# Transformer block: HGRN and retention heads, output projection, gated convolutional FFN

A Trainium2 kernel in Tile, and a series of changes to it. Each change is traced through the code, then its result is given.

The kernel runs four HGRN heads and four retention heads over 2048 tokens in four groups of 512, then an output projection, a second norm and an FFN with a convolution. Most large products use F16 high and low halves, three matmuls each in `mm3`, accumulating in the PSUM tags "pj" and "tu". For each step `s` a sweep of one group is woven by `weave` with the projection of the next group, while `tick` emits weight loads and, one tick later, the work on what was loaded. Each head's output is normalised per token, transposed and stored in `self.mixd` in DRAM, from which the output projection takes it. Tile places every semaphore and hands out slots per tag, so the order of first writes and the last readers of each tile decide what can wait on what.

## The inputs

The reference program's inputs, by name, type and shape:

~~~text
x: float32 [1, 2048, 1024]
c: float32 [1, 1024]
ctx: float32 [1, 256, 1024]
c_ctx: float32 [1024]
w_mod: float32 [1, 1024, 6144]
b_mod: float32 [1, 6144]
norm1_g: float32 [1, 1024]
w_in: float32 [1, 1024, 4608]
hgrn_lb: float32 [2, 2, 512]
hgrn_norm_g: float32 [1, 512]
ret_decay: float32 [1, 2, 4]
ret_norm_g: float32 [1, 512]
w_out: float32 [1, 1024, 1024]
norm2_g: float32 [1, 1024]
w_up: float32 [1, 1024, 5632]
conv_w: float32 [1, 3, 2816]
conv_b: float32 [1, 2816]
w_down: float32 [1, 2816, 1024]
final_g: float32 [1024]
~~~

## The kernel

This version passes the check below. Parts that the changes do not touch are left out, as marked.

~~~python
from contextlib import ExitStack
from itertools import chain
import numpy as np
import concourse.bass as bass
import concourse.tile as tile
from concourse import mybir
F32 = mybir.dt.float32
F16 = mybir.dt.float16
BF16 = mybir.dt.bfloat16
I32 = mybir.dt.int32
U8 = mybir.dt.uint8
AF = mybir.ActivationFunctionType
ALU = mybir.AluOpType
PSUM = bass.MemoryType.PSUM
P = 128
SEQ = 2048
D = 1024
KT = D // P
G = 512
NG = SEQ // G
CT = 256
NH = 4
FF = 2816
NF = FF // P
NJ = NF // 2
NIN = 4608
EPS = 1e-6
WR = 2
KL = 3
B = 32
LEVELS = (1, 2, 4, 8, 16, 32, 64)
V_N1, V_N2, V_LB, V_HN, V_RN, V_BM = 0, 8, 16, 32, 36, 40
NV = 88
KEPT = ("K0", "K1", "Q0", "Q1", "FG", "KTt", "ou0")
BANKS = dict(pj=3, sc=2, tu=3)
BUFS = dict(z=14, vg=7, q=4, wr=2, xs=3, Kl=KL, A=2, gate=NG + 1)
H = G // 2
RING = 10
SEQUENCE = 0, 1, 5, 6, 4, 3, 2
def view(t, off, dims):
    return bass.AP(t.tensor, t.offset + off, [t.ap[0]] + dims)
class Kern:
    def __init__(self, ctx, tc, I, out, dbg=None):
        self.ctx, self.tc, self.nc, self.I, self.out = ctx, tc, tc.nc, I, out
        self.dbg = dbg or {}
        self.mixp = {}
        self.nkq, self.todo, self.loaded = 0, [], []
    def dump(self, name, ap):
        if name in self.dbg:
            self.nc.sync.dma_start(self.dbg[name], ap)
    def rstd(self, pool, ssq, n, count):
        nc = self.nc
        v, y, t = (self.wp.tile([P, 4], F32, tag=f"rs_{a}", bufs=1 + (a == "y"), name="rs_" + a)[:, :n] for a in "vyt")
        nc.gpsimd.tensor_scalar(v, ssq, 1.0 / count, EPS, ALU.mult, ALU.add)
        nc.gpsimd.tensor_tensor(y, v, self.mhalf[:, :n], ALU.pow)
        nc.gpsimd.tensor_tensor(t, y, y, ALU.mult)
        nc.gpsimd.tensor_tensor(t, t, v, ALU.mult)
        nc.gpsimd.tensor_scalar(t, t, -0.5, 1.5, ALU.mult, ALU.add)
        nc.gpsimd.tensor_tensor(y, y, t, ALU.mult)
        return y
    def ps(self, tag, shape, name):
        return self.psum.tile(shape, F32, tag=tag, bufs=BANKS[tag], name=name)
    def mm3(self, ps, lhs, rhs, start, stop):
        mm = self.nc.tensor.matmul
        mm(ps, lhs(0), rhs(0), start=start, stop=False, skip_group_check=True)
        mm(ps, lhs(0), rhs(1), start=False, stop=False, skip_group_check=True)
        mm(ps, lhs(1), rhs(0), start=False, stop=stop, skip_group_check=True)
    def pow2(self, pool, src, n, name):
        nc = self.nc
        t = self.wp.tile([P, n], F32, tag="p2t", bufs=2, name="p2t")
        i = pool.tile([P, n], F32, tag=name + "i", bufs=1, name="p2i")
        s = pool.tile([P, n], F32, tag=name + "s", bufs=2, name="p2s")
# ... lines 73 to 79 left out
    def allsum(self, cols, tag="tu"):
        o = self.ps(tag, [P, 1], "allsum")
        n = cols.shape[-1]
        for i in range(n):
            self.nc.tensor.matmul(o, self.onesq, cols[:, i:i + 1], start=i == 0, stop=i == n - 1, skip_group_check=True)
        return o
    def allmax(self, col, tag="tu"):
        row = self.ps(tag, [1, P], "row")
        self.nc.tensor.matmul(row, col, self.ident, start=True, stop=True, skip_group_check=True)
        m = self.wp.tile([1, 1], F32, tag="allmax", bufs=2, name="allmax")
        self.nc.vector.tensor_reduce(m, row, mybir.AxisListType.X, ALU.max)
        o = self.ps(tag, [P, 1], "allmax")
        self.nc.tensor.matmul(o, view(self.ones[0:1], 0, [[0, P]]), m, start=True, stop=True, skip_group_check=True)
        return o
    def setup(self):
        nc, tc, ctx, I = self.nc, self.tc, self.ctx, self.I
        self.psum = ctx.enter_context(tc.tile_pool(name="psum", bufs=1, space=PSUM))
        self.cp = cp = ctx.enter_context(tc.tile_pool(name="const", bufs=1))
        self.wp = ctx.enter_context(tc.tile_pool(name="weights", bufs=1))
        self.kp = ctx.enter_context(tc.tile_pool(name="kept", bufs=1))
        dp = ctx.enter_context(tc.tile_pool(name="dram", bufs=1, space=bass.MemoryType.DRAM))
        self.mixd = [dp.tile([P, SEQ], F32, name=f"mixd{k}") for k in range(KT)]
        self.x1d = [dp.tile([P, D], F32, name=f"x1d{i}") for i in range(SEQ // P)]
        self.actd = [[dp.tile([P, NJ, 2, G], F16, name=f"actd{m}{t}") for t in range(2)] for m in range(7)]
        self.wdd = {m: dp.tile([P, NJ, G], F32, name=f"wdd{m}") for m in (3, 4, 5, 6)}
        self.mixctx = ExitStack()
        self.mp = self.mixctx.enter_context(tc.tile_pool(name="mix", bufs=1))
        self.ep = ep = self.mixctx.enter_context(tc.tile_pool(name="early", bufs=1, side="right"))
        self.hxd = [[dp.tile([P, 4, 2, H], F16, name=f"hxd{g}{m}") for m in range(7)] for g in range(NG)]
        self.hc = [ep.tile([P, 4, 2, P], F16, name=f"hc{m}") for m in range(7)]
        self.X = {}
        self.ident = cp.tile([P, P], F32, name="ident")
        self.masks = ep.tile([P, 5 * B], U8, name="masks")
        self.mhalf = cp.tile([P, 4], F32, name="mhalf")
        nc.gpsimd.memset(self.mhalf, -0.5)
        self.ones = cp.tile([P, 1], F32, name="ones")
        nc.gpsimd.memset(self.ones, 1.0)
        self.onesq = view(self.ones, 0, [[0, P]])
        self.dqx = cp.tile([P, 2], F32, name="dqx")
        self.xx = cp.tile([P, 1], F32, name="xx")
        self.sv = cp.tile([P, NV], F32, name="sv")
        self.cw = cp.tile([P, 4 * NF], F32, name="cw")
        self.modT = cp.tile([P, 2, 48], F32, name="modT")
        self.ssqB = cp.tile([P, NH, NG], F32, name="ssqB")
        self.lb = ep.tile([P, 2, NH], F32, name="lb")
        self.omlb = ep.tile([P, 2, NH], F32, name="omlb")
        self.silc = ep.tile([P, KT], F32, name="silc")
        self.silb = self.mp.tile([P, KT, B], F32, tag="Tb", bufs=1, name="silb")
        nc.vector.memset(self.silb, 0.0)
        self.sel = ep.tile([P, 2], F32, name="sel")
        mp = self.mp
        sc = mp.tile([2 * KT, P], F32, tag="Kl", bufs=KL, name="s_c")
# ... lines 132 to 137 left out
        s2 = mp.tile([NV, P], F32, tag="Kl", bufs=KL, name="s2")
# ... lines 139 to 145 left out
        s1 = mp.tile([4 * NF, P], F32, tag="Kl", bufs=KL, name="s1")
# ... lines 147 to 157 left out
    def small_vectors(self):
# ... lines 159 to 166 left out
        mf = self.mp.tile([P, 5 * B], F32, tag="Kl", bufs=KL, name="mf")
        nc.gpsimd.dma_start(mf, self.I["masks"])
        nc.vector.tensor_copy(self.masks, mf)
    def lower_bounds(self):
# ... lines 171 to 173 left out
        tmp = self.mp.tile([P, 24], F32, tag="Tb", bufs=1, name="tmp")
# ... lines 175 to 184 left out
    def mod_rows(self, rows, nr, j4):
        nc = self.nc
        if nr == 2:
            rs = self.mp.tile([P, 512], F32, tag="Kl", bufs=KL, name="modrow")
            nc.scalar.copy(rs, rows)
            rows = rs
        ps = self.ps("tu", [P, 4, 2], "modt_ps")
        for j in range(4):
            sel = self.sel if nr == 2 else self.ones
            nc.tensor.matmul(ps[:, j, :nr], rows[:, j * P:(j + 1) * P], sel, start=True, stop=True, skip_group_check=True)
        o = self.modT[:, :nr, 4 * j4:4 * j4 + 4].rearrange("p d j -> p j d")
        bm = view(self.sv, V_BM + 4 * j4, [[1, 4], [0, nr]])
        nc.vector.tensor_tensor(o, ps[:, :, :nr], bm, ALU.add)
    def mod_loads(self):
        nc = self.nc
        wsrc = self.I["w_mod"][0].rearrange("(k p) n -> p k n", p=P)
        self.wm = []
        for j4, places in ((2, ("hx",) * 4), (3, ("hx",) * 4), (0, KEPT[:4]), (1, ("FG", "KTt", "ou0", "ou1"))):
            for k, tag in zip(range(0, KT, 2), places):
                w = self.slot_tile([P, 2, 512], F32, tag, "wm")
                nc.sync.dma_start(w, wsrc[:, k:k + 2, 512 * j4:512 * j4 + 512])
                self.wm += [(j4, k + i, w[:, i]) for i in range(2)]
            if j4 == 3:
                place = [h.rearrange("p k a t -> p (k a t)").bitcast(F32) for h in self.hc]
                place.append(self.slot_tile([P, G], F32, "qs", "x3"))
                self.x3 = self.load_rows(NG - 1, place)
            if j4 in (3, 1):
                self.items0[0 if j4 == 3 else 4][0]()
    def mod_first(self):
        nc = self.nc
        for j4, k, w in self.wm:
            if k == 0:
                ps = self.ps("sc", [P, 512], "mod_ps")
            q = k % 4 * B
            nc.tensor.matmul(ps[q:q + B], self.silb[:, k], w, start=k < 4, stop=k >= 4, skip_group_check=True)
            if k == KT - 1:
                if j4 == 2:
                    self.small_vectors()
                self.mod_rows(ps, 2, j4)
    def mod_later(self, j4):
        nc = self.nc
        wsrc = self.I["w_mod"][0].rearrange("(k p) n -> p k n", p=P)
        st = {}
        def item(k0):
            def load():
                st[k0] = w = [self.slot_tile([P, 512], F32, "q", "wm") for _ in range(2)]
                for kk in range(2):
                    nc.sync.dma_start(w[kk], wsrc[:, k0 + kk, 512 * j4:512 * j4 + 512])
            def comp():
                if k0 == 0:
                    st["acc"] = self.slot_tile([P, 512], F32, "FG", "macc")
                acc, w = st["acc"], st[k0]
                for kk in range(2):
                    c = self.silc[:, k0 + kk:k0 + kk + 1]
                    if k0 + kk == 0:
                        nc.vector.tensor_scalar(acc, w[kk], c, None, ALU.mult)
                    else:
                        nc.vector.scalar_tensor_tensor(acc, w[kk], c, acc, ALU.mult, ALU.add)
                if k0 + 2 == KT:
                    self.mod_rows(acc, 1, j4)
            return load, comp
        return [item(k0) for k0 in range(0, KT, 2)]
    def tick(self, n=2):
        for comp in self.loaded:
            comp()
        now, self.todo = self.todo[:n], self.todo[n:]
        for load, _ in now:
            if load:
                load()
        self.loaded = [c for _, c in now]
    def slot_tile(self, shape, dt, tag, name):
        if tag == "hx":
            return self.ep.tile(shape, dt, tag=tag, bufs=RING, name=name)
        pool = self.wp if tag in ("z", "vg", "q", "wr") else self.kp if tag in KEPT else self.fp if tag[0] in "xy" else self.mp
        return pool.tile(shape, dt, tag=tag, bufs=BUFS.get(tag, 1), name=name)
    def modulation(self, cpool, pool, gain, sc, sh, dqcol, room=1.0):
# ... lines 261 to 263 left out
        A = cpool.tile(shp, F32, name=f"A{dqcol}")
        B = cpool.tile(shp, F32, name=f"B{dqcol}")
        U = pool.tile(shp, F32, tag="ra", bufs=4, name="modu")
        nc.vector.tensor_scalar(U, sc, 1.0, None, ALU.add)
        nc.vector.tensor_tensor(U, U, gain, ALU.mult)
        j = pool.tile(shp, F32, tag="ra", bufs=4, name="modj")
        q = pool.tile([P, 2], F32, tag="wdq", bufs=4, name="modq")
        ax = mybir.AxisListType.XY if len(shp) == 3 else mybir.AxisListType.X
        for i, (v, n) in enumerate(((U, 2.0 * D), (sh, 2.0))):
            nc.vector.scalar_tensor_tensor(j, v, n * room ** 2, v, ALU.mult, ALU.mult)
            nc.vector.tensor_reduce(q[:, i:i + 1], j, ax, ALU.add)
        if dqcol:
            sb = pool.tile([P, 1], F32, tag="edge", bufs=2, name="sumb")
# ... lines 277 to 286 left out
    def load_rows(self, g, place):
        src = self.I["ctx"][0] if g is None else self.I["x"][0, g * G:(g + 1) * G]
        xn = [place[2 * i:2 * i + 2] for i in range(len(place) // 2)]
        for i, x in enumerate(xn):
            for h in range(2):
                self.nc.sync.dma_start(x[h], src[i * P:(i + 1) * P, h * 512:h * 512 + 512])
        return xn
    def norm_rows(self, g, xn):
        nc = self.nc
        nt = len(xn)
        if g == NG - 1:
            self.junk = self.mp.tile([P, 512], F16, tag="qf3", bufs=1, name="junk")
        sq = self.mp.tile([P, 4, 2], F32, tag="sq8", bufs=2, name="sq8")
# ... lines 300 to 305 left out
        ssq = self.mp.tile([P, 4], F32, tag="ssq", bufs=2, name="ssq")
# ... lines 307 to 315 left out
    def transposed(self, xn, k, bank):
        tp = self.ps(bank, [P, G], "tp")
        for i, x in enumerate(xn):
            self.nc.tensor.transpose(tp[:, i * P:(i + 1) * P], x[k // 4][:, k % 4 * P:(k % 4 + 1) * P], self.ident)
        return tp[:, :len(xn) * P]
    def first_blocks(self, g, xn, places, bank, early=0):
# ... lines 322 to 324 left out
        X = self.hc if g is None else [None] * 7
        if g is not None:
            self.X[g] = X
        def pair(m, k, v, eng):
            if X[m] is None:
                X[m] = self.slot_tile([P, 4, 2, H], F16, "hx", "hx")
            nc.scalar.copy(X[m][:, k, 0], v)
            eng.tensor_tensor(X[m][:, k, 1], v, X[m][:, k, 0], ALU.subtract)
            if k == 3 and g is not None:
                nc.sync.dma_start(self.hxd[g][m], X[m])
        sub = lambda o, x, y: nc.vector.tensor_tensor(o, x, y, ALU.subtract)
        b = []
        for k in range(4):
            for r in range(2):
# ... lines 339 to 342 left out
                A, B = (v[:, which, kk:kk + 1] for v in (A, B))
# ... lines 344 to 373 left out
        def piece(tag, size, i, st):
            if not st:
                st.append(self.slot_tile([P, size], F32, tag, name))
            return st[0][:, i * G // parts:(i + 1) * G // parts]
# ... lines 378 to 383 left out
    def with_blocks(self, proj, blocks):
        for j in range(18):
            next(proj)
            if j in (5, 6, 7, 8, 9) or j > 11:
                next(blocks, None)
            yield
        yield from chain(proj, blocks)
    def features(self, h, g, ms=SEQUENCE):
        if g in self.X:
            return self.X.pop(g)
        X = [None] * 7
        for m in ms:
            X[m] = self.slot_tile([P, 4, 2, H], F16, "hx", "hx")
            self.nc.sync.dma_start(X[m], self.hxd[g][m])
        return X
# ... lines 399 to 418 left out
    def unit(self, mm, shape, banks, temps, evac, lin=(None, None), first=False):
# ... lines 420 to 454 left out
        def kept(o, ps, f):
            if lin[f] is None:
                nc.scalar.copy(o, ps)
            else:
                nc.scalar.activation(o, ps, AF.Copy, scale=lin[f])
# ... lines 460 to 484 left out
    def whole(self, c, s):
        if s is None:
            return c
        self.nc.vector.tensor_tensor(s, c, s, ALU.add)
        return s
    def scaled(self, o, c, s, dq):
        if s is None:
            self.nc.scalar.activation(o, c, AF.Copy, scale=dq)
        else:
            self.nc.vector.scalar_tensor_tensor(o, c, dq, s, ALU.mult, ALU.add)
    def head_unit(self, mm, shape, evac, lin=(None, None), first=False):
        n = int(np.prod(shape[1:]))
        ct = self.mp.tile([P, 2, H], F32, tag="ct", bufs=2, name="ct")
        cb = self.mp.tile([P, H], F32, tag="cb", bufs=2, name="cb")
        temps = [ct[:, 0, :n], ct[:, 1, :n], cb[:, :n]]
        if len(shape) == 3:
            temps = [v.rearrange("p (c t) -> p c t", t=P) for v in temps]
        return self.unit(mm, shape, ("pj", "pj"), temps, evac, lin, first)
    def fm(self, W, X, n):
        def mm(ps, m, start, stop=True, w=None):
            w = W[m if w is None else w]
            for k in range(4):
                self.mm3(ps, lambda q: w[:, q, k], lambda q: X[m][:, k, q], start and k == 0, stop and k == 3)
        return mm, [P, n]
    def tm(self, W, X, n):
        def mm(ps, m, start, stop=True, w=None):
            w = W[m if w is None else w]
            for i in range(n // P):
                for k in range(4):
                    self.mm3(ps[:, i], lambda q: X[m][:, k, q, i * P:(i + 1) * P], lambda q: w[:, q, k],
                             start and i == 0 and k == 0, stop and i == n // P - 1 and k == 3)
        return mm, [P, n // P, P]
    def single(self, mm, shape, dq, out):
        nc = self.nc
        n = int(np.prod(shape[1:]))
        s = self.mp.tile([P, H], F32, tag="cb", bufs=2, name="cs")[:, :n]
        if len(shape) == 3:
            s = s.rearrange("p (c t) -> p c t", t=P)
        pa = self.ps("pj", shape, "pa")
        mm(pa, 0, True)
        nc.scalar.activation(s, pa, AF.Copy, scale=dq)
        yield
        pb = self.ps("pj", shape, "pb")
        mm(pb, 4, True, False, 0)
        yield
        mm(pb, 2, False, True, 1)
        nc.vector.scalar_tensor_tensor(out(1), pb, dq, s, ALU.mult, ALU.add)
        yield
        mm(pa, 1, False)
        nc.scalar.activation(out(0), pa, AF.Copy, scale=dq)
        yield
    def pair_blocks(self, raws, W, s, neg):
        nc = self.nc
        def emit(m, v):
            sc = neg if m == 3 else s
            nc.scalar.activation(W[m][:, 0], v, AF.Copy, scale=sc)
            nc.vector.scalar_tensor_tensor(W[m][:, 1], v, sc, W[m][:, 0], ALU.mult, ALU.subtract)
        blocks = [r[:, 4 * c:4 * c + 4] for r in raws for c in range(2)]
        yield from self.left_blocks(blocks, emit, nc.gpsimd.tensor_tensor)
    def scales(self, ssq, dqx, tag, bank="tu"):
        nc, kp = self.nc, self.kp
        s, i = self.pow2(self.wp, self.allsum(ssq, bank), 1, "w")
        neg = kp.tile([P, 1], F32, tag="neg", bufs=2, name="neg")
        nc.vector.tensor_scalar(neg, s, -1.0, None, ALU.mult)
        dq = kp.tile([P, 1], F32, tag=tag, bufs=2, name="dq")
# ... lines 550 to 554 left out
    def head_weights(self, h):
# ... lines 556 to 565 left out
        for nm, tag, cols in want:
            raws, st = [], {}
            def load(cols=cols, raws=raws, tag="ou2" if h == 0 and nm == "q" else "wr"):
                for c in cols:
                    raws.append(self.slot_tile([P, KT, P], F32, tag, "raw"))
                    nc.sync.dma_start(raws[-1], src[:, :, c:c + P])
            def start(nm=nm, tag=tag, raws=raws, st=st):
                n = len(raws)
                w = [self.slot_tile([P, 2, 4, P], F16, tag, "w_" + nm) for _ in range(7 if n == 2 else 2)]
                ssq = self.kp.tile([P, n], F32, tag=f"ssqw{n}", bufs=2, name="ssqw")
# ... lines 576 to 589 left out
            def more(st=st):
                next(st["steps"], None)
                next(st["steps"], None)
# ... lines 593 to 596 left out
    def kq_tiles(self):
        self.nkq = 1 - self.nkq
        return [self.slot_tile([P, 2, G], F32, f"{a}{self.nkq}", a) for a in "KQ"]
# ... lines 600 to 602 left out
        def evac(d, half, c, s):
            nc.scalar.activation(FG[:, d, half * n // 2:(half + 1) * n // 2], self.whole(c, s), AF.Sigmoid, scale=dq)
# ... lines 605 to 608 left out
    def totals(self, T, T2):
        tv = T.rearrange("p d (b two) -> p d b two", two=2)
        self.nc.vector.tensor_tensor(T2, tv[:, :, :, 0], tv[:, :, :, 1], ALU.mult)
        return T2
    def hg_context(self, pool, h, W, st):
        nc = self.nc
        n = CT
        FG = self.slot_tile([P, 2 * 2 * CT], F32, "KTt", "cFG")
        T = FG[:, :2 * n].rearrange("p (d t) -> p d t", d=2)
        yield from self.decay_gates(T, self.hc, h, n, W)
        KK = pool.tile([P, 2, n], F32, tag="A", bufs=2, name="cKK")
        nc.vector.tensor_scalar(KK, T, -1.0, 1.0, ALU.mult, ALU.add)
        w, dq = W["vg"]
        V = pool.tile([P, 2, P], F32, tag="Kl", bufs=KL, name="cV")
        yield from self.single(*self.tm(w, self.hc, P), dq, lambda half: V[:, half:half + 1])
        Tc = pool.tile([P, 2, 2], F32, tag="T128", bufs=2, name="cT128")
        o = 2 * n
        for lv in LEVELS:
# ... lines 627 to 631 left out
            T = self.totals(T, Tc if lv == 64 else FG[:, o:o + n // lv].rearrange("p (d t) -> p d t", d=2))
# ... lines 633 to 638 left out
        KTt = pool.tile([P, 2, 2, P], F32, tag="Kl", bufs=KL, name="cKT")
# ... lines 640 to 647 left out
    def context_states(self, pool, st, up, dec):
        nc = self.nc
        for d, order in ((0, (0, 1)), (1, (1, 0))):
            s0 = pool.tile([P, P], F32, tag=f"S{d}", bufs=3 - d, name="cs0")
            s1 = pool.tile([P, P], F32, tag=f"S{d}", bufs=3 - d, name="cs1")
# ... lines 653 to 655 left out
    def gate_tile(self):
        return self.mp.tile([P, G], F32, tag="gate", bufs=NG + 1, name="gate")
    def hg_proj(self, pool, h, g, W, pr, cur, first=False):
        nc = self.nc
        X = self.features(h, g)
        FG = self.slot_tile([P, 2, G], F32, "FG", "FG")
        yield from self.decay_gates(FG, X, h, G, W, first)
        qs = pool.tile([P, G], F32, tag="qs", bufs=1, name="qs")
        w, dq = W["q"]
        yield from self.single(*self.fm(w, X, H), dq, lambda half: qs[:, half * H:(half + 1) * H])
        K, Q = self.kq_tiles()
# ... lines 667 to 669 left out
        ks = pool.tile([P, G], F32, tag="Kl", bufs=KL, name="ks")
        nc.gpsimd.tensor_tensor(ks, K[:, 0], K[:, 1], ALU.add)
        V = pool.tile([P, 4, P], F32, tag="V", bufs=2, name="V")
        gate = self.gate_tile().rearrange("p (c t) -> p c t", t=P)
        w, dq = W["vg"]
        def evac(f, half, c, s):
            cs = slice(2 * half, 2 * half + 2)
            if f:
                nc.scalar.activation(gate[:, cs], self.whole(c, s), AF.Sigmoid, scale=dq)
            else:
                self.scaled(V[:, cs], c, s, dq)
        yield from self.head_unit(*self.tm(w, X, H), evac, (dq, None), first)
        pr.update(FG=FG, K=K, Q=Q, qs=qs, ks=ks, V=V, gate=gate)
    def hg_sweep1(self, pool, h, g, slot, pr, st):
        nc = self.nc
        FG, K, Q, qs, ks, V, gate = (pr[n] for n in ("FG", "K", "Q", "qs", "ks", "V", "gate"))
        A = pool.tile([P, 4, P], F32, tag="A", bufs=2, name="A")
        Ad = pool.tile([P, 4, B], F32, tag="Ad", bufs=1, name="Ad")
# ... lines 688 to 693 left out
        T = FG
        T128 = pool.tile([P, 2, 4], F32, tag=f"T128_{slot}", bufs=1, name="T128")
        for li, lv in enumerate(LEVELS):
            nb = G // (2 * lv)
            near = 2 * lv <= B
            if near:
                Kl = pool.tile([P, G], F32, tag="Kl", bufs=KL, name="Kl")
# ... lines 701 to 715 left out
            T = self.totals(T, T128 if lv == 64 else
                            pool.tile([P, 2, nb], F32, tag="Ta" if lv in (1, 4, 16) else "Tb", bufs=1, name="T2"))
# ... lines 718 to 740 left out
        nc.scalar.copy(Uf, uf)
        nc.scalar.copy(qf, Q[:, 1])
        ub = self.ps("tu", [P, 4, P], "ub")
        for c in range(4):
# ... lines 745 to 748 left out
        for i, c in enumerate((3, 2, 1, 0)):
            nc.tensor.matmul(op[:, c], A[:, c], V[:, c], start=(i == 0), stop=False, skip_group_check=True)
            nc.tensor.matmul(op[:, c], Q[:, 0, c * P:(c + 1) * P], Sb, start=False, stop=(i == 3), skip_group_check=True)
            S2 = KTt[:, 0, c] if c else pool.tile([P, P], F32, tag="S1", bufs=2, name="Sb")
# ... lines 753 to 757 left out
        nc.scalar.copy(opart, op)
        st["grp"][g] = dict(qf=qf, Uf=Uf, T128=T128, op=opart, gate=gate)
    def slot_tiles(self, slot):
        return (self.slot_tile([P, 2, G], F32, f"ou{slot}", "ou"),
                self.mp.tile([P, G], F32, tag=f"qf{slot}", bufs=1, name="qf"))
    def fwd_state(self, pool, st, r, tag):
        nc = self.nc
        o2 = self.ps("tu", [P, 4, P], "o2")
        Sf = st["Sf"]
        for c in range(4):
            nc.tensor.matmul(o2[:, c], r["qf"][:, c * P:(c + 1) * P], Sf, start=True, stop=True, skip_group_check=True)
            S2 = r["Uf"][:, c] if c < 3 else pool.tile([P, P], F32, tag="S0", bufs=3, name="Sf")
            nc.vector.scalar_tensor_tensor(S2, Sf, r["T128"][:, 0, c:c + 1], r["Uf"][:, c], ALU.mult, ALU.add)
            Sf = S2
        st["Sf"] = Sf
        return o2
    def head_out(self, pool, o, scr):
        nc = self.nc
        ssq = pool.tile([P, 4], F32, tag="ossq", bufs=2, name="ossq")
        for c in range(4):
            nc.scalar.activation(scr, o[:, c], AF.Square, accum_out=ssq[:, c:c + 1])
        return self.rstd(pool, ssq, 4, P)
    def head_transpose(self, o):
        nc = self.nc
        tp = self.ps("tu", [P, 4, P], "otp")
        for c in range(4):
            nc.tensor.transpose(tp[:, c], o[:, c], self.ident)
        return tp
    def hg_sweep2(self, pool, h, g, st):
# ... lines 787 to 792 left out
        r["rs"] = self.head_out(pool, o, r["qf"][:, :P])
    def hg_sweep2b(self, pool, h, g, st):
        nc = self.nc
        r = st["grp"][g]
        nc.vector.tensor_tensor(r["op"], r["op"], view(r["rs"], 0, [[1, 4], [0, P]]), ALU.mult)
        tp = self.head_transpose(r["op"])
        m = r["qf"] if h < NH - 1 else pool.tile([P, G], F32, tag="Kl", bufs=KL, name="m")
        nc.scalar.copy(m, tp.rearrange("p c t -> p (c t)"))
        nc.sync.dma_start(self.mixd[h][:, g * G:(g + 1) * G], m)
    def weave(self, main, filler, n_main, n_fill):
        done = 0
        for j, _ in enumerate(main):
            while filler is not None and done * n_main < (j + 1) * n_fill:
                done += 1
                if next(filler, self) is self:
                    filler = None
        for _ in filler or ():
            pass
    def step(self, h, i, W, cur, prev, pr):
# ... lines 812 to 817 left out
        else:
            main = iter(())
        if prev is not None:
            (self.hg_sweep2 if hgp else self.ret_sweep2)(pool, (h - 1) % NH, i, prev)
        for j in range(3):
            next(main, None)
            yield
            if i == 0 and j == (1 if hg else 0) and h < 2 * NH:
                yield from (self.hg_context if hg else self.ret_context)(pool, h % NH, W, cur)
        if h or i:
            self.tick(self.n_tick)
        if prev is not None:
            (self.hg_sweep2b if hgp else self.ret_sweep2b)(pool, (h - 1) % NH, i, prev)
        yield from main
        if h or i:
            self.tick(self.n_tick)
    def heads(self):
        nc, pool = self.nc, self.mp
        W, items = self.W0, self.items0
        self.mod_first()
        items[5][0]()
        place = [self.gate_tile() for _ in range(4)]
        xc = self.load_rows(None, place)
        self.norm_rows(NG - 1, self.x3)
        for _, comp in items[:4]:
            comp()
        self.lower_bounds()
        self.mod1 = self.modulation(self.ep, pool, view(self.sv, V_N1, [[0, 2], [1, 8]]), self.modT[:, :, 8:16],
                                    self.modT[:, :, 0:8], 0, 1.3)
        ftags = "Kl", "Kl", "qf0", "qf1", "K0", "Q0"
        for _ in self.first_blocks(NG - 1, self.x3, self.places(ftags, "ftmp"), "pj", 1):
            pass
        for _, comp in items[4:]:
            comp()
        for w, dq in W.values():
            nc.vector.tensor_tensor(dq, dq, self.dqx[:, 0:1], ALU.mult)
        prev, items = None, []
        cur = dict(grp={}, sg={})
        pr = {}
        first = self.hg_proj(pool, 0, NG - 1, W, pr, cur, True)
        zq = ("z",) * 7 + ("q",)
        rows = lambda g, tags: self.norm_rows(g, self.load_rows(g, [p() for p in self.places(tags, f"x{g}")]))
        x2 = rows(2, zq)
        for _ in self.with_blocks(first, self.first_blocks(2, x2, self.places(ftags, "ftmp"), "tu")):
            pass
        Wn = W
        for s in range(4 * 2 * NH):
            h, i = divmod(s, NG)
            hn, inn = divmod(s + 1, NG)
            if i == 0:
                if h < 2 * NH - 1:
                    Wn, items = self.head_weights(h + 1)
                    n = -(-len(items) // 6)
                    if NH <= h < 2 * NH - 1:
                        mods = [it for c in ((4, 5, 6), (7, 8, 9), (10, 11))[h - NH] for it in self.mod_later(c)]
                        pairs = [items[k:k + 2] for k in range(0, len(items), 2)]
                        none = [(None, lambda: None)] * 2
                        items = []
                        while pairs or mods:
                            items += (pairs.pop(0) if pairs else none) + (mods[:2] or none)
                            mods = mods[2:]
                        n = 4
                    self.todo += items
                else:
                    items = self.out_weights()
                    self.todo += items[:5]
                    n = 1
                self.n_tick = n
            if i == NG - 1:
                while self.todo or self.loaded:
                    self.tick(4)
                if h == 2 * NH - 1:
                    self.todo += items[5:]
            blocks = None
            if s == 0:
# ... lines 893 to 899 left out
            prn = {}
            nxt = cur if inn else dict(grp={}, sg={})
            if hn < 2 * NH:
                filler = (self.hg_proj if hn < NH else self.ret_proj)(pool, hn % NH, NG - 1 - inn, Wn if inn == 0 else W, prn, nxt, *((True,) if blocks else ()))
# ... lines 904 to 916 left out
    def ret_consts(self):
# ... lines 918 to 920 left out
        tmp = self.mp.tile([P, 44], F32, tag="Tb", bufs=1, name="tmp")
# ... lines 922 to 936 left out
        self.Dm = cp.tile([P, NH, P], F32, name="Dm")
        self.qd = cp.tile([P, 2, NH], F32, name="qd")
        self.kd = cp.tile([P, 2, NH], F32, name="kd")
        self.cd = cp.tile([P, 2, NH], F32, name="cd")
        nc.scalar.activation(self.cd, lg.rearrange("p (d h) -> p d h", d=2), AF.Exp, scale=float(P))
        ramp = self.mp.tile([P, 4, P], F32, tag="Kl", bufs=KL, name="ramp")
# ... lines 943 to 945 left out
        e = self.mp.tile([P, 2, P], F32, tag="Kl", bufs=KL, name="re")
# ... lines 947 to 972 left out
    def ret_context(self, pool, h, W, st):
        nc = self.nc
        t = pool.tile([P, 2 * CT], F32, tag="qs", bufs=1, name="rckv")
# ... lines 976 to 980 left out
        (up,) = yield from self.ret_increments(h, kT, V, pool.tile([P, 2, 2, P], F32, tag="Kl", bufs=KL, name="rcK"))
        self.context_states(pool, st, lambda d, c: up[:, c, d], lambda d, c: self.cd[:, d, h:h + 1])
        yield
    def silu_bound(self, h, g, gate):
        junk = self.mp.tile([P, G], F16, tag="cb", bufs=2, name="junk")
        self.nc.scalar.activation(junk, gate.rearrange("p c t -> p (c t)"), AF.Square, accum_out=self.ssqB[:, h, g:g + 1])
    def ret_gate(self, h, g, W, cur):
        nc = self.nc
        w, dq = W["g"]
        X = self.features(NH + h, g, (0, 4, 2, 1))
# ... lines 991 to 994 left out
    def ret_proj(self, pool, h, g, W, pr, cur):
        nc = self.nc
        X = self.features(NH + h, g)
        qk, pt = self.kq_tiles()
        cos = pool.tile([P, G], F32, tag="Ta", bufs=1, name="cos")
        sin = pool.tile([P, G], F32, tag="Kl", bufs=KL, name="sin")
        for i, r in enumerate((cos, sin)):
            nc.sync.dma_start(r, self.I["rope"][:, i, g * G:(g + 1) * G])
        w, dq = W["z"]
        if "dqk" not in W:
            W["dqk"] = self.kp.tile([P, 1], F32, tag="dqk", bufs=2, name="dqk")
            nc.vector.tensor_scalar(W["dqk"], dq, P ** -0.5, None, ALU.mult)
        def kq(f, half, c, s):
            self.scaled(qk[:, 1 - f, half * H:(half + 1) * H], c, s, dq if f else W["dqk"])
        yield from self.head_unit(*self.fm(w, X, H), kq, (W["dqk"], dq))
        for b in range(4):
            nc.scalar.dma_start(pt[32 * b:32 * b + 32], qk[32 * (b ^ 1):32 * (b ^ 1) + 32])
        V = pool.tile([P, 4, P], F32, tag="V", bufs=2, name="rV")
        if h < NH - 1:
            w, dqv = W["vg"]
            gate = self.gate_tile().rearrange("p (c t) -> p c t", t=P)
            def vg(f, half, c, s):
                cs = slice(2 * half, 2 * half + 2)
                if f:
                    c = self.whole(c, s)
                    nc.scalar.activation(gate[:, cs], c, AF.Silu, scale=dqv)
                else:
                    self.scaled(V[:, cs], c, s, dqv)
            yield from self.head_unit(*self.tm(w, X, H), vg, (dqv, None))
            self.silu_bound(h, g, gate)
            cur["sg"][g] = gate
        else:
            w, dqv = W["v"]
            yield from self.single(*self.tm(w, X, H), dqv, lambda half: V[:, 2 * half:2 * half + 2])
        for t, r, eng in ((qk, cos, nc.vector), (pt, sin, nc.gpsimd)):
            eng.tensor_tensor(t, t, view(r, 0, [[0, 2], [1, G]]), ALU.mult)
        nc.vector.tensor_tensor(qk, qk, pt, ALU.add)
        pr.update(qk=qk, V=V)
    def ret_sweep1(self, pool, h, g, slot, pr, st):
        nc = self.nc
        qk, V = pr["qk"], pr["V"]
        sc = self.ps("sc", [P, 4, P], "rsc")
        for c in range(4):
            cs = slice(c * P, (c + 1) * P)
            nc.tensor.matmul(sc[:, c], qk[:, 1, cs], qk[:, 0, cs], start=True, stop=True, skip_group_check=True)
        A = pool.tile([P, 4, P], F32, tag="A", bufs=2, name="rA")
        nc.vector.tensor_tensor(A, sc, view(self.Dm, h * P, [[0, 4], [1, P]]), ALU.mult)
        yield
        Kt = self.slot_tile([P, 2, 4, P], F32, "KTt", "Kt")
        ups = yield from self.ret_increments(h, qk[:, 1], V, Kt)
        ou, qf = self.slot_tiles(slot)
        nc.scalar.copy(qf, qk[:, 0])
        Uf = ou[:, 1].rearrange("p (c t) -> p c t", t=P)
        for i in range(2):
            nc.scalar.copy(Uf[:, 2 * i:2 * i + 2], ups[i][:, :, 0])
        op = self.ps("sc", [P, 4, P], "rop")
        for c in range(4):
            nc.tensor.matmul(op[:, c], A[:, c], V[:, c], start=True, stop=True, skip_group_check=True)
        opart = ou[:, 0].rearrange("p (c t) -> p c t", t=P)
        nc.scalar.copy(opart, op)
        yield
        ob = self.ps("sc", [P, 4, P], "rob")
        Sb = st["Sb"]
        for c in (3, 2, 1, 0):
            nc.tensor.matmul(ob[:, c], qk[:, 0, c * P:(c + 1) * P], Sb, start=True, stop=True, skip_group_check=True)
            S2 = Kt[:, 0, c] if c else pool.tile([P, P], F32, tag="S1", bufs=2, name="rSb")
            nc.vector.scalar_tensor_tensor(S2, Sb, self.cd[:, 1, h:h + 1], ups[c // 2][:, c % 2, 1], ALU.mult, ALU.add)
            Sb = S2
            yield
        st["Sb"] = Sb
        nc.vector.scalar_tensor_tensor(opart, ob, self.qd[:, 1, h:h + 1], opart, ALU.mult, ALU.add)
        st["grp"][g] = dict(qf=qf, Uf=Uf, T128=view(self.cd, h, [[NH, 2], [0, 4]]), op=opart)
    def ret_sweep2(self, pool, h, g, st):
        nc = self.nc
        r = st["grp"][g]
        o2 = self.fwd_state(pool, st, r, "S0")
        o = r["op"]
        nc.vector.scalar_tensor_tensor(o, o2, self.qd[:, 0, h:h + 1], o, ALU.mult, ALU.add)
        r["rs"] = self.head_out(pool, o, r["qf"][:, :P])
    def ret_sweep2b(self, pool, h, g, st):
        nc = self.nc
        r = st["grp"][g]
        for c in range(4):
            nc.vector.scalar_tensor_tensor(r["op"][:, c], r["op"][:, c], r["rs"][:, c:c + 1], st["sg"][g][:, c], ALU.mult, ALU.mult)
        tp = self.head_transpose(r["op"])
        m = pool.tile([P, G], F32, tag="Kl", bufs=KL, name="m")
        nc.scalar.copy(m, tp.rearrange("p c t -> p (c t)"))
        nc.sync.dma_start(self.mixd[4 + h][:, g * G:(g + 1) * G], m)
    def broadcast_cols(self, dtile, dst, j0):
        nc = self.nc
        for half in range(2):
            ps = self.ps("tu", [P, 4, P], "bc")
            for j in range(4):
                d = dtile(j)
                nc.vector.tensor_scalar(d, self.ident, self.modT[:, 0, j0 + 4 * half + j:j0 + 4 * half + j + 1], None, ALU.mult)
                nc.tensor.matmul(ps[:, j], view(self.ones, 0, [[0, P]]), d, start=True, stop=True, skip_group_check=True)
            nc.scalar.copy(dst[:, half * 512:half * 512 + 512], ps.rearrange("p j t -> p (j t)"))
    def out_weights(self):
        nc, I = self.nc, self.I
        self.so = self.cp.tile([P, 2, KT], F32, name="so")
        self.q8 = self.cp.tile([P, KT], F32, name="q8")
        self.wo = [None] * KT
        gain = lambda k: self.sv[:, V_HN + k:V_HN + k + 1]
        raws = {}
        def item(k):
            def load():
                raws[k] = self.wp.tile([P, D], F32, tag="wr", bufs=WR, name="wor")
                nc.sync.dma_start(raws[k], I["w_out"][0, k * P:(k + 1) * P])
            def comp():
                if k == 0:
                    self.g1b = self.slot_tile([P, D], F32, "FG", "g1b")
                    dg = self.mp.tile([P, 2, P], F32, tag="Tb", bufs=1, name="diag")
                    self.broadcast_cols(lambda j: dg[:, j % 2], self.g1b, 16)
                w = self.wo[k] = [self.slot_tile([P, 2, 512], F16, "q" if 2 * k + half < 4 else "z", "wo") for half in range(2)]
                raw = raws[k]
                nc.vector.tensor_tensor(raw, raw, self.g1b, ALU.mult)
                q = self.q8[:, k:k + 1]
                nc.scalar.activation(w[1].rearrange("p a n -> p (a n)"), raw, AF.Square, scale=gain(k), accum_out=q)
                s, i = self.pow2(self.wp, self.allsum(q), 1, "w")
                nc.vector.tensor_copy(self.so[:, 0, k:k + 1], s)
                nc.vector.tensor_copy(self.so[:, 1, k:k + 1], i)
                rk = self.wp.tile([P, 1], F32, tag="rk", bufs=2, name="rk")
                nc.vector.tensor_tensor(rk, s, gain(k), ALU.mult)
                for half in range(2):
                    v = raw[:, half * 512:half * 512 + 512]
                    nc.scalar.activation(w[half][:, 0], v, AF.Copy, scale=rk)
                    nc.vector.scalar_tensor_tensor(w[half][:, 1], v, rk, w[half][:, 0], ALU.mult, ALU.subtract)
            return load, comp
        return [item(k) for k in range(KT)]
    def mixed_pairs(self, g):
        nc, pool = self.nc, self.kp
        q = pool.tile([P, 1], F32, tag="edge", bufs=2, name="q1")
# ... lines 1127 to 1129 left out
        mm = pool.tile([P, 2], F32, tag="tap", bufs=2, name="mm")
# ... lines 1131 to 1133 left out
        smk = pool.tile([P, KT], F32, tag="ra", bufs=4, name="smk")
# ... lines 1135 to 1145 left out
        for k0 in range(0, KT, 2):
            f = self.wp.tile([P, 2, G], F32, tag="wr", bufs=WR, name="mxf")
# ... lines 1148 to 1153 left out
    def x1_tiles(self, g):
        o = []
        for t in (("FG", "KTt", "ou0", "y6"), ("y11", "y12"), ("y13", "K0", "K1"), ("Q0", "Q1", "FG", "KTt"))[g]:
            n = 2 if t in ("y11", "y12", "y13") else 1
            w = self.slot_tile([P, n, D], F32, t, "x1")
            o += [w[:, i] for i in range(n)]
        return o
    def out_product(self, g):
# ... lines 1162 to 1164 left out
        for i in range(4):
# ... lines 1166 to 1168 left out
            ssq = self.kp.tile([P, 2], F32, tag="ssq", bufs=2, name="ssq2")
# ... lines 1170 to 1180 left out
    def modulated(self, f, k, xn):
        A2, B2, _ = self.mod2
        self.nc.scalar.activation(f, self.transposed(xn, k, "sc"), AF.Identity, bias=B2[:, k:k + 1], scale=A2[:, k:k + 1])
    def feat_pair(self, x, v, eng):
        self.nc.scalar.copy(x[:, 0], v)
        eng.tensor_tensor(x[:, 1], v, x[:, 0], ALU.subtract)
    def second_norm_a(self, t, xa):
        place = (2, 4, 0, 3, 1, 5, 6) if t == 0 else (11, 12, 9, 8, 10, 7, 13)
        X = self.feats[t] = [None] * 7
# ... lines 1190 to 1198 left out
    def second_norm_b(self, t, xb):
        nc = self.nc
        X = self.feats[t]
# ... lines 1202 to 1244 left out
    def work(self, n):
        while n and self.bg:
            if next(self.bg[0], self) is self:
                self.bg.pop(0)
            else:
                n -= 1
    def ffn_setup(self):
        nc, cp = self.nc, self.cp
        self.onesb = cp.tile([P, 1], BF16, name="onesb")
# ... lines 1254 to 1268 left out
    def up_weights(self, j, ty):
# ... lines 1270 to 1277 left out
        W = [self.slot_tile([P, 2, 4, P], F16, "z", "w7") for _ in range(7)]
        ssq = kp.tile([P, 2], F32, tag="ssqw2", bufs=2, name="ssqw")
# ... lines 1280 to 1288 left out
        if ty == 0:
            tap = kp.tile([P, 2, 3], F32, tag="taps", bufs=2, name="taps")
            nc.vector.tensor_scalar(tap, view(self.cw, j, [[NJ, 2], [NF, 3]]), dq, None, ALU.mult)
            row = kp.tile([P, 2], F32, tag="row", bufs=2, name="row")
# ... lines 1293 to 1296 left out
        else:
            row = self.rows.pop(j)
            q = kp.tile([P, 2], F32, tag="wdq", bufs=4, name="q")
# ... lines 1300 to 1338 left out
    def gate_evac(self, j, t, act, ends):
# ... lines 1340 to 1342 left out
        def evac(f, half, c, s):
# ... lines 1344 to 1350 left out
            if not ends[f]:
                ends[f][4] = self.kp.tile([P, 4, 2], F32, tag=f"edge{f}", bufs=2, name="edge")
# ... lines 1353 to 1367 left out
    def up_evac(self, j, t, act):
        dq = self.W[j, 1][1]
        def evac(f, half, c, s):
            c = self.whole(c, s)
            a = act[t][f][:, half * G:half * G + G]
            self.nc.vector.scalar_tensor_tensor(a, c, dq, a, ALU.mult, ALU.mult)
        return evac
# ... lines 1375 to 1377 left out
        def emit(m, v):
            p = self.slot_tile([P, 2, G], F16, "vg", "st")
            nc.scalar.activation(p[:, 0], v, AF.Copy, scale=s)
            nc.vector.scalar_tensor_tensor(p[:, 1], v, s, p[:, 0], ALU.mult, ALU.subtract)
            nc.sync.dma_start(self.actd[m][t][:, j], p)
# ... lines 1383 to 1403 left out
    def down_weights(self, m, n):
# ... lines 1405 to 1407 left out
        W = [self.slot_tile([P, 4, 2, G], F16, tag, "wd") for tag in tags]
# ... lines 1409 to 1425 left out
    def act_load(self, m, t, n):
        src = self.actd[m][t]
        X = []
# ... lines 1429 to 1434 left out
    def ffn_down(self):
        nc, I, kp = self.nc, self.I, self.kp
        q = kp.tile([P, 1], F32, tag="neg", bufs=2, name="qd")
# ... lines 1438 to 1440 left out
        ndn = kp.tile([P, 1], F32, tag="neg", bufs=2, name="ndn")
# ... lines 1442 to 1450 left out
        C = {}
# ... lines 1452 to 1495 left out
        for s, (n, m, t) in enumerate(loads):
# ... lines 1497 to 1506 left out
            for i in range(4):
# ... lines 1508 to 1510 left out
                A = lambda half: C["A", t, i, half]
                B = lambda half: C["B", t, i, half]
# ... lines 1513 to 1541 left out
    def run(self):
# ... lines 1543 to 1546 left out
        self.fp = ctx.enter_context(tc.tile_pool(name="feats", bufs=1, side="right"))
# ... lines 1548 to 1573 left out
_INS = ['x', 'c', 'ctx', 'c_ctx', 'w_mod', 'b_mod', 'norm1_g', 'w_in', 'hgrn_lb', 'hgrn_norm_g', 'ret_decay',
        'ret_norm_g', 'w_out', 'norm2_g', 'w_up', 'conv_w', 'conv_b', 'w_down', 'final_g']
def kernel(**inputs):
# ... lines 1577 to 1582 left out
    for name, a in named.items():
        arrays[f"in_{name}_dram"] = a
        I[name] = nc.dram_tensor(f"in_{name}_dram", a.shape, mybir.dt.from_np(a.dtype), kind="ExternalInput").ap()
    out = nc.dram_tensor("out_0_dram", (1, SEQ, D), F32, kind="ExternalOutput").ap()
# ... lines 1587 to 1591 left out
~~~

## The check

Each version is built for the chip and then run in the instruction-level simulator with its race detector on. The run must end, and the outputs must be finite and agree with the reference within bounds. A version can fail by a data race (a PSUM bank conflict among them), a semaphore race, a deadlock, NaN or inf, wrong values, a read of memory that it has not written, or a refusal by the build. The simulator fills memory that was never written with NaN and refuses most reads of bytes that still belong to an earlier tile. Tile gives a tile its slot at its first write; tiles of one tag take their slots in the order in which the code first writes them, while other ready work may be reordered; a deadlock over slots is found when the kernel is built.

## Change 1, to the kernel above

~~~diff
--- before.py
+++ after.py
@@ -1027,7 +1027,9 @@
             w, dqv = W["v"]
             yield from self.single(*self.tm(w, X, H), dqv, lambda half: V[:, 2 * half:2 * half + 2])
         for t, r, eng in ((qk, cos, nc.vector), (pt, sin, nc.gpsimd)):
-            eng.tensor_tensor(t, t, view(r, 0, [[0, 2], [1, G]]), ALU.mult)
+            ins = eng.tensor_tensor(t, t, view(r, 0, [[0, 2], [1, G]]), ALU.mult)
+            if t is qk:
+                self.tc.keep_in_program_order(ins)
         nc.vector.tensor_tensor(qk, qk, pt, ALU.add)
         pr.update(qk=qk, V=V)
     def ret_sweep1(self, pool, h, g, slot, pr, st):
~~~

The change takes the instruction that multiplies `qk` by `cos` in `ret_proj` and passes it to `self.tc.keep_in_program_order`. Two things are to be checked: whether everything the pinned multiply waits for, including slots for `cos`, `sin` and `V`, can finish without work placed behind it, and whether the four DMAs that fill `pt` have read `qk` before the multiply overwrites it.

At `s` = 15, `hn, inn = divmod(s + 1, NG)` gives 4 and 0, so the filler is `ret_proj` for group 3, woven between the pieces of the last HGRN step, whose sweep is `hg_sweep1`. In `weave` the first filler piece follows the step's first yield, and that piece loads `cos` under "Ta", which has `bufs=1`. The only reader of `cos` is the pinned multiply, after the last yield of `ret_proj`. Between them lies the sweep's level loop, where `totals` writes `T2` under "Ta" for `lv in (1, 4, 16)`.

`cos` is written first and takes the one slot. The `totals` product waits for that slot, which only the multiply gives back. The multiply reads nothing of `T2`, but the pin keeps it behind the `nc.vector` product coded ahead of it. Product waits for slot, slot for multiply, multiply for product: the circle is closed.

The four `nc.scalar.dma_start` calls are coded before the multiply. Tile tracks their reads of `qk` against the overwrite, so `pt` is sound. The schedule still cannot be built.

Verdict: it deadlocks.

Result: the version deadlocked.

~~~text
DeadlockException: Deadlock detected!
Tile macc_13287 (needed by I-13288, InstTensorScalarPtr from kernel.py::240) is waiting for a slot of tag 'FG' of pool 'kept' (bufs=1); all of that tag's slots are held by FG_11580.
Tile T2_12258 (needed by I-12259, InstTensorTensor from kernel.py::611) is waiting for a slot of tag 'Ta' of pool 'mix' (bufs=1); all of that tag's slots are held by cos_12215.
Tile wm_13292 (needed by I-13294, InstDMACopy from kernel.py::232) is waiting for a slot of tag 'q' of pool 'weights' (bufs=4); all of that tag's slots are held by wm_13134, wm_13135, wm_13138, wm_13139.
Tile raw_13475 (needed by I-13476, InstDMACopy from kernel.py::571) is waiting for a slot of tag 'wr' of pool 'weights' (bufs=2); all of that tag's slots are held by raw_13130, raw_13132.
[cut]
~~~

## Change 2, to the kernel above

~~~diff
--- before.py
+++ after.py
@@ -227,9 +227,8 @@
         st = {}
         def item(k0):
             def load():
-                st[k0] = w = [self.slot_tile([P, 512], F32, "q", "wm") for _ in range(2)]
-                for kk in range(2):
-                    nc.sync.dma_start(w[kk], wsrc[:, k0 + kk, 512 * j4:512 * j4 + 512])
+                st[k0] = w = self.wp.tile([P, 2, 512], F32, tag="wr", bufs=WR, name="wm")
+                nc.sync.dma_start(w, wsrc[:, k0:k0 + 2, 512 * j4:512 * j4 + 512])
             def comp():
                 if k0 == 0:
                     st["acc"] = self.slot_tile([P, 512], F32, "FG", "macc")
@@ -237,9 +236,9 @@
                 for kk in range(2):
                     c = self.silc[:, k0 + kk:k0 + kk + 1]
                     if k0 + kk == 0:
-                        nc.vector.tensor_scalar(acc, w[kk], c, None, ALU.mult)
+                        nc.vector.tensor_scalar(acc, w[:, kk], c, None, ALU.mult)
                     else:
-                        nc.vector.scalar_tensor_tensor(acc, w[kk], c, acc, ALU.mult, ALU.add)
+                        nc.vector.scalar_tensor_tensor(acc, w[:, kk], c, acc, ALU.mult, ALU.add)
                 if k0 + 2 == KT:
                     self.mod_rows(acc, 1, j4)
             return load, comp
@@ -776,7 +775,8 @@
         ssq = pool.tile([P, 4], F32, tag="ossq", bufs=2, name="ossq")
         for c in range(4):
             nc.scalar.activation(scr, o[:, c], AF.Square, accum_out=ssq[:, c:c + 1])
-        return self.rstd(pool, ssq, 4, P)
+        r = self.rstd(pool, ssq, 4, P)
+        nc.vector.tensor_tensor(o, o, view(r, 0, [[1, 4], [0, P]]), ALU.mult)
     def head_transpose(self, o):
         nc = self.nc
         tp = self.ps("tu", [P, 4, P], "otp")
@@ -790,11 +790,10 @@
         o = r["op"]
         nc.vector.tensor_tensor(o, o, o2, ALU.add)
         nc.vector.tensor_tensor(o, o, r["gate"], ALU.mult)
-        r["rs"] = self.head_out(pool, o, r["qf"][:, :P])
+        self.head_out(pool, o, r["qf"][:, :P])
     def hg_sweep2b(self, pool, h, g, st):
         nc = self.nc
         r = st["grp"][g]
-        nc.vector.tensor_tensor(r["op"], r["op"], view(r["rs"], 0, [[1, 4], [0, P]]), ALU.mult)
         tp = self.head_transpose(r["op"])
         m = r["qf"] if h < NH - 1 else pool.tile([P, G], F32, tag="Kl", bufs=KL, name="m")
         nc.scalar.copy(m, tp.rearrange("p c t -> p (c t)"))
@@ -870,13 +869,8 @@
                     n = -(-len(items) // 6)
                     if NH <= h < 2 * NH - 1:
                         mods = [it for c in ((4, 5, 6), (7, 8, 9), (10, 11))[h - NH] for it in self.mod_later(c)]
-                        pairs = [items[k:k + 2] for k in range(0, len(items), 2)]
-                        none = [(None, lambda: None)] * 2
-                        items = []
-                        while pairs or mods:
-                            items += (pairs.pop(0) if pairs else none) + (mods[:2] or none)
-                            mods = mods[2:]
-                        n = 4
+                        items = items[:4] + mods + items[4:]
+                        n = 3
                     self.todo += items
                 else:
                     items = self.out_weights()
@@ -1070,12 +1064,11 @@
         o2 = self.fwd_state(pool, st, r, "S0")
         o = r["op"]
         nc.vector.scalar_tensor_tensor(o, o2, self.qd[:, 0, h:h + 1], o, ALU.mult, ALU.add)
-        r["rs"] = self.head_out(pool, o, r["qf"][:, :P])
+        self.head_out(pool, o, r["qf"][:, :P])
     def ret_sweep2b(self, pool, h, g, st):
         nc = self.nc
         r = st["grp"][g]
-        for c in range(4):
-            nc.vector.scalar_tensor_tensor(r["op"][:, c], r["op"][:, c], r["rs"][:, c:c + 1], st["sg"][g][:, c], ALU.mult, ALU.mult)
+        nc.vector.tensor_tensor(r["op"], r["op"], st["sg"][g], ALU.mult)
         tp = self.head_transpose(r["op"])
         m = pool.tile([P, G], F32, tag="Kl", bufs=KL, name="m")
         nc.scalar.copy(m, tp.rearrange("p c t -> p (c t)"))
~~~

The change loads `mod_later`'s weights into "wr", places its items after the first four weight items, and moves the `rstd` multiply into `head_out`. Two things are to be checked: whether each "wr" slot is freed by readers that need no load queued behind it in `tick`'s order, and whether each `r["op"]` is scaled by `rstd`'s result exactly once before `head_transpose`.

`load` now takes one `[P, 2, 512]` F32 tile, 4096 bytes a partition like a raw `[P, KT, P]` tile, and "wr" has `WR = 2` slots. `tick` emits the comps of the previous loads and then three loads, so a third `wm` waits for an earlier one's slot. That slot's readers are the two multiplies in its own `comp`; they need its own DMA, `silc` and `acc`, and "FG" is given back by the last HGRN sweep or by `mod_rows` of the preceding `j4`, both coded ahead. Raw tiles are read by `start` and `more`; `pair_blocks` writes tiles of the weight's own tag, and the projections that free those load no "wr" tile. No reader waits for a load behind it.

`head_out` squares the four chunks of `o`, then multiplies `o` in place by `view(r, 0, [[1, 4], [0, P]])`, one factor per token and chunk. In `hg_sweep2` and `ret_sweep2`, `o` is `r["op"]`. `hg_sweep2b` loses its multiply and `ret_sweep2b` keeps only the gate, so each `r["op"]` is scaled once, ahead of `head_transpose`.

Verdict: it passes the check.

Result: the version passed the check.

## Change 3, on top of change 2

~~~diff
--- before.py
+++ after.py
@@ -227,8 +227,9 @@
         st = {}
         def item(k0):
             def load():
-                st[k0] = w = self.wp.tile([P, 2, 512], F32, tag="wr", bufs=WR, name="wm")
-                nc.sync.dma_start(w, wsrc[:, k0:k0 + 2, 512 * j4:512 * j4 + 512])
+                st[k0] = w = [self.slot_tile([P, 512], F32, "q", "wm") for _ in range(2)]
+                for kk in range(2):
+                    nc.sync.dma_start(w[kk], wsrc[:, k0 + kk, 512 * j4:512 * j4 + 512])
             def comp():
                 if k0 == 0:
                     st["acc"] = self.slot_tile([P, 512], F32, "FG", "macc")
@@ -236,9 +237,9 @@
                 for kk in range(2):
                     c = self.silc[:, k0 + kk:k0 + kk + 1]
                     if k0 + kk == 0:
-                        nc.vector.tensor_scalar(acc, w[:, kk], c, None, ALU.mult)
+                        ins = nc.vector.tensor_scalar(acc, w[kk], c, None, ALU.mult)
                     else:
-                        nc.vector.scalar_tensor_tensor(acc, w[:, kk], c, acc, ALU.mult, ALU.add)
+                        ins = nc.vector.scalar_tensor_tensor(acc, w[kk], c, acc, ALU.mult, ALU.add)
                 if k0 + 2 == KT:
                     self.mod_rows(acc, 1, j4)
             return load, comp
@@ -484,7 +485,7 @@
     def whole(self, c, s):
         if s is None:
             return c
-        self.nc.vector.tensor_tensor(s, c, s, ALU.add)
+        self.last = self.nc.vector.tensor_tensor(s, c, s, ALU.add)
         return s
     def scaled(self, o, c, s, dq):
         if s is None:
~~~

The change returns `mod_later`'s weights to pairs of "q" tiles with one DMA each, and binds instructions to `ins` and `self.last`. Two things are to be checked: whether the four "q" slots serve the `w` tiles of three items a tick beside the head weights under that tag without a circular wait, and whether `ins` and `self.last` leave the emitted instructions and their order unaffected.

Each mod item takes two `[P, 512]` tiles of "q", which has 4 slots, and `n = 3` puts three items, six tiles, in one tick. The first two items fill the slots; the third waits for the first item's `comp`. That `comp` reads its own `w[0]` and `w[1]`, `silc` and `acc`, and "FG", which `acc` takes, is freed by the last HGRN sweep or by `mod_rows` of the `j4` before it. None of these needs the third load. A one-column head weight takes two tiles (`range(7 if n == 2 else 2)`), read by `single`, whose matmuls use features and "pj" banks and no mod tile. The last HGRN projection with `W["q"]` is woven at `s` = 14, while the first mod tick comes at `s` = 16. Every wait points to work that can finish, so no circle forms.

`ins` is a local of `comp` that no line reads, and no printed line reads `self.last`. The bound calls keep their engine, operands and position, and `whole` still returns `s`. The emitted instructions equal those of the version it starts from at these places, apart from the tiles `w` names.

Verdict: it passes the check.

Result: the version passed the check.
